# A change to a kernel

A Trainium2 kernel in raw Bass. Each change is traced through the code before it is run; then its result is given, and at the end why.

## The inputs

From the reference program:

~~~python
D_MODEL = 1024
BATCH = 1
SEQ = 512
DEPTH = 2
N_MIXERS = 4
RMS_EPS = 1e-6
LN_EPS = 1e-5
SSD_EXPAND = 2
SSD_D_INNER = SSD_EXPAND * D_MODEL
SSD_HEAD_DIM = 64
SSD_N_HEADS = SSD_D_INNER // SSD_HEAD_DIM
SSD_N_GROUPS = 8
SSD_HEADS_PER_GROUP = SSD_N_HEADS // SSD_N_GROUPS
SSD_D_STATE = 128
SSD_CONV = 4
SSD_CHUNK = 128
SSD_BC_DIM = SSD_N_GROUPS * SSD_D_STATE
SSD_CONV_DIM = SSD_D_INNER + 2 * SSD_BC_DIM
SSD_IN_DIM = SSD_D_INNER + SSD_CONV_DIM + SSD_N_HEADS
CONF_WIDTH = D_MODEL
CONF_KERNEL = 31
LRU_WIDTH = 1280
LRU_BLOCK = 256
LRU_N_BLOCKS = LRU_WIDTH // LRU_BLOCK
LRU_CONV = 4
LRU_C = 8.0
SGU_CHUNK = 128
SGU_FFN = 4 * D_MODEL
SGU_HALF = SGU_FFN // 2
SGU_GROUPS = 8
SGU_GROUP_DIM = SGU_HALF // SGU_GROUPS
FFN_HIDDEN = 2816
FFN_CONV = 3
_first_inputs = first_inputs
_narrow_inputs = first_inputs
DEPTH_2 = 1
MEM_LEN = 256
MLA_HEADS = 8
QK_NOPE = 64
QK_ROPE = 32
V_HEAD = 64
Q_LORA = 256
KV_LORA = 256
ROPE_THETA = 10000.0
Q_BLOCK = 128
S5_GROUP_CH = 16
def setup_inputs(seed=0):
    out = dict(first_inputs(seed))
    for name, value in second_inputs(seed + 1).items():
        if name != "x":
            out[name + "_2"] = value
    return out
def setup_inputs(seed=0):
    import zlib
    import numpy as np
    out = dict(_drawn_inputs(seed))
    spreads = {}
    factors = {}
    for name, (base, spread) in spreads.items():
        noise = np.random.default_rng([zlib.crc32(name.encode()), seed]).standard_normal(out[name].shape)
        drawn = base * np.exp(spread * noise) if base else spread * noise
        out[name] = __import__('jax').numpy.asarray(drawn.astype(out[name].dtype))
    for name, factor in factors.items():
        out[name] = (out[name] * factor).astype(out[name].dtype)
    return out
~~~

## The kernel

This version passes the check below. Parts that the changes do not touch are left out, as marked.

~~~python
from contextlib import ExitStack
import numpy as np
import concourse.bass as bass
from concourse import mybir
F32 = mybir.dt.float32
F32R = mybir.dt.float32r
BF16 = mybir.dt.bfloat16
I32 = mybir.dt.int32
ALU = mybir.AluOpType
ACT = mybir.ActivationFunctionType
AX = mybir.AxisListType
P = 128
T = 512
D = 1024
NK = D // P
TC = T // P
NSLOT = 2
NBANK = 4
SLOT = 8 * 512
PAD = 3
D_INNER, HEADS, CONV_DIM = 2048, 32, 4096
FFN, FFN_TILES = 2816, 22
CONF_TAPS = 31
# ... lines 24 to 30 left out
class Count:
    def __init__(self, start=0):
        self.s, self.dyn, self.per, self.s0 = start, 0, 0, 0
    @property
    def v(self):
        return self.s + self.dyn
    def inc(self, k=1):
        self.s += k
    def enter(self, i, per):
        self.s0, self.per, self.dyn = self.s, per, i * per
    def leave(self, n):
        assert self.s - self.s0 == self.per, (self.s - self.s0, self.per)
        self.s, self.dyn = self.s0 + n * self.per, 0
def at(ap, i):
    return ap[:, i, :] if isinstance(i, int) else ap[:, bass.ds(i, 1), :].squeeze(1)
def col(ap, i):
    return ap[:, i:i + 1] if isinstance(i, int) else ap[:, bass.ds(i, 1)]
# ... lines 48 to 80 left out
def build(nc, A, out):
    ctx = ExitStack()
    with ctx:
# ... lines 84 to 89 left out
        def sem(name):
            return ctx.enter_context(nc.semaphore(name))
# ... lines 92 to 101 left out
        par.add("dw_w", A["b_dw_w"][0].rearrange("k (n p) -> (k n) p", p=P))
        for name in ("dw_b", "ln_g", "ln_b", "pw2_b"):
            par.add(name, rows_of(A["b_" + name][0]))
        for name in ("q_norm_g", "kv_norm_g", "s5_d", "ln1_g", "ln1_b", "mem_ln_g", "mem_ln_b", "ln2_g", "ln2_b"):
            par.add(name, rows_of(A[name + "_2"][0]))
        for name in ("s5_a_re", "s5_a_im"):
            par.add(name, A[name + "_2"][0].rearrange("(n two) p -> n (two p)", two=2))
        NPB = par.blocks
        NPB_TILES = -(-NPB // 4)
        ident = sb("ident", [P, P])
        ones = sb("ones", [P, P])
        tri = sb("tri", [P, P])
        stri = sb("stri", [P, P])
        kc = sb("kc", [P, 4])
        pcol = sb("pcol", [P, NPB * P])
        hT = sb("hT", [P, NK, T])
        uT, uT_r = sb2("uT", [P, NK, T])
        sq, sq_r = sb2("sq", [P, NK, T])
        wring, wlo = zip(*[sb2(f"wring{r}", [P, SLOT]) for r in range(NSLOT)])
# ... lines 121 to 127 stand in the diff
            n = int(np.prod(shape))
            if dt == BF16:
                n = (n + 1) // 2
            a = top[0]
            top[0] += n
            assert top[0] <= ARENA, (top[0], ARENA)
            ap = arena[:, a:a + n]
            if dt != F32:
                ap = ap.bitcast(dt)
            if len(shape) == 2:
                ap = ap.rearrange("p (a b) -> p a b", b=shape[1])
            elif len(shape) == 3:
                ap = ap.rearrange("p (a b c) -> p a b c", b=shape[1], c=shape[2])
            return ap
        def carve_r(*shape):
            a = top[0]
            ap = carve(*shape)
            r = arena_r[:, a:top[0]]
            return ap, r if len(shape) == 1 else r.rearrange("p (a b) -> p a b", b=shape[1])
        def pcols(name, i, n=1):
            return cols(pcol, par.base[name] + i, n)
        def pc(name, i=0):
            return col(pcol, par.base[name] + i)
        tp = [ctx.enter_context(nc.psum_tensor(f"tp{i}", [P, T], F32)) for i in range(NBANK)]
        mp = [ctx.enter_context(nc.psum_tensor(f"mp{i}", [P, T], F32)) for i in range(4)]
        w_ready = [sem(f"w_ready{r}") for r in range(NSLOT)]
        tile_done = sem("tile_done")
        tile_evac = sem("tile_evac")
# ... lines 156 to 165 left out
        dve_chain = sem("dve_chain")
# ... lines 167 to 177 left out
        top[0] = 0
# ... lines 179 to 203 left out
        top[0] = ARENA - NSLOT * SLOT
        flat = lambda b: b[:].rearrange("p a b -> p (a b)")
        whi = [carve_r(SLOT) for _ in range(NSLOT)]
        wdhi = [(flat(uT), flat(uT_r)), (flat(sq), flat(sq_r))]
        u_lo, u_hi = (uT, uT_r), (sq, sq_r)
        h_lo = (hT, uT_r)
        top[0] = NBANK * T + 16 * T
        yhi = carve_r(16, T)
        top[0] = NBANK * T
        y_lo = carve_r(16, T)
        top[0] = NBANK * T
        ffa = carve(FFN_TILES, T)
        sgate = [carve(T) for _ in range(2)]
        ffhi = carve_r(FFN_TILES, T)
        top[0] = NBANK * T
        ff_lo = carve_r(FFN_TILES, T)
        top[0] = NBANK * T
        hg = carve(NK, T + CONF_TAPS - 1)
        glu_a = [carve(T) for _ in range(2)]
        glu_b = [carve(T) for _ in range(2)]
# ... lines 224 to 229 stand in the diff
        hq = carve(2, T)
        hkv = carve(2, T)
        us, us_r = carve_r(4, T)
        cosT = carve(T)
        sinT = carve(T)
        kro = carve(T)
        krr = carve(T)
        sc_consts = carve(4 + 64)
        second_top = top[0]
        posi = carve(T, dt=I32)
        ang = carve(T)
        turns = carve(T)
        wkr = carve(NK, 64)
        assert top[0] <= ARENA - NSLOT * SLOT
        top[0] = second_top
# ... lines 245 to 256 left out
        wuq = uT[:, 0:3, :].rearrange("p a b -> p (a b)").rearrange("p (k n) -> p k n", n=768)
        wrot = uT[:, 3, :].rearrange("p (k h n) -> p k h n", k=2, n=32)
        wukv = uT[:, 4:8, :].rearrange("p a b -> p (a b)").rearrange("p (k n) -> p k n", n=1024)
        S5T = 16
        top[0] = second_top
# ... lines 262 to 281 left out
        ct5 = [uT[:, k, :] for k in range(2)]
        st5 = [uT[:, 2 + k, :] for k in range(2)]
        pr5 = [uT[:, 4 + k, :] for k in range(4)]
        top[0] = ARENA - 4 * T
        us_hi, us_lo = carve_r(4, T), (us, us_r)
        top[0] = ARENA - NK * T
        gm_hi, gm_lo = carve_r(NK, T), (gm, gm_r)
        top[0] = NBANK * T
# ... lines 290 to 306 left out
        top[0] = 0
        wgu = (wring[0], wring[1], flat(uT), flat(sq))
# ... lines 309 to 342 left out
        top[0] = 0
# ... lines 344 to 349 left out
        top[0] = 0
# ... lines 351 to 379 left out
            "actturned",
            "actT",
            "down",
            "y0", "y1",
            "scattered",
        )}
        gathered = [sem(f"gathered{b}") for b in range(2)]
        fin_in = sem("fin_in")
        fin_ready = sem("fin_ready")
        var_ready, rs_ready = sem("var_ready"), sem("rs_ready")
        wait_taken = sem("wait_taken")
        moe_row = sem("moe_row")
        moe_again = sem("moe_again")
        block = ctx.enter_context(nc.Block())
        GPER = {"pe": 13, "act": 15, "dve": 20}
# ... lines 395 to 400 stand in the diff
        dend_ready = sem("dend_ready")
        def phase_end(eng, me, ph):
            ph.inc()
            eng.drain().then_inc(done[me], 1)
            for other in done:
                if other != me:
                    eng.wait_ge(done[other], ph.v)
        @block.sync
        def _(sp):
            tiles = Count()
            state = {"slots": 0, "last": 0}
            def slot(n_tiles, parts):
                r = state["slots"] % NSLOT
                if state["slots"] >= NSLOT:
                    sp.wait_ge(tile_done, tiles.v - state["last"])
                for dst, src in parts(wring[r]):
                    sp.dma_start(dst, src).then_inc(w_ready[r], 16)
                state["slots"] += 1
                state["last"] = n_tiles
                tiles.inc(n_tiles)
            def loop(n, slots_per, tiles_per, body):
                sp.wait_ge(tile_done, tiles.s - state["last"])
                state["last"] = tiles_per // slots_per
                s0 = state["slots"]
# ... lines 425 to 428 left out
                state["slots"] = s0 + n * slots_per
            def thirds(w, k, c0, n):
                def parts(ring):
# ... lines 432 to 435 left out
                    return [(dst[:, a:b, :], src[:, a:b, :]) for a, b in zip(cuts, cuts[1:])]
# ... lines 437 to 520 left out
            def quarter(w, k, c0, n):
                def parts(ring):
# ... lines 523 to 525 left out
                    return [(dst[:, :, a:b], src[:, :, a:b]) for a, b in zip(cuts, cuts[1:])]
# ... lines 527 to 538 left out
            for two in range(2):
                half = slice(64 * two, 64 * two + 64)
# ... lines 541 to 599 left out
            with sp.Else():
                sp.nop()
# ... lines 602 to 613 left out
        def _(pool):
            ph = Count()
            chain = Count()
            def link(ins):
                chain.inc()
                ins.then_inc(pool_chain, 1)
                pool.wait_ge(pool_chain, chain.v)
# ... lines 621 to 647 left out
            for n in range(2 * TC):
                before = TOK_TILES + 2 * n if n < TC else RES_TILES + 2 * (n - TC)
                pool.wait_ge(tile_evac, before + 2)
# ... lines 651 to 660 left out
            def m_gather(n, b, q):
                wait(moe["conv"], n + 1)
                wait(moe["turned"], n - 1)
                pool.nop().then_inc(wait_taken, 1)
                G.indirect_dma_start(out=xe[b], out_offset=None, in_=xtab,
                                     in_offset=bass.IndirectOffsetOnAxis(ap=sidx[q], axis=0)).then_inc(gathered[b], 16)
            def m_scatter(n, b, q):
# ... lines 668 to 670 left out
                pool.nop().then_inc(wait_taken, 1)
# ... lines 672 to 696 left out
            with pool.Else():
                pool.nop()
# ... lines 699 to 701 left out
        def _(pe):
            ph = Count()
            tiles = Count()
            slots = Count()
            nsq, nstat = Count(), Count()
            nw, nx = Count(), Count()
            def slot_wait():
                r = slots.s % NSLOT
                pe.wait_ge(w_ready[r], 48 * (slots.s // NSLOT + 1) + 48 // NSLOT * slots.dyn)
                slots.inc()
# ... lines 712 to 716 left out
            def tile(mms, lo=0, hi=P, n=T):
                b = tp[tiles.s % NBANK]
                if tiles.s >= NBANK:
                    pe.wait_ge(tile_evac, tiles.v - NBANK + 1)
# ... lines 721 to 724 left out
            def turn(srcs):
                b = tp[tiles.s % NBANK]
                if tiles.s >= NBANK:
                    pe.wait_ge(tile_evac, tiles.v - NBANK + 1)
                for k, src in enumerate(srcs):
                    m = src.shape[0]
                    n = src.shape[1]
                    ins = nc.tensor.transpose(b[0:n, k * P:k * P + m], src, ident[0:m, 0:m])
# ... lines 733 to 739 left out
            def proj_split(k, xhi, x, hi, order, fresh=False, each=None):
                r = slots.s % NSLOT
                slots.inc()
                n = len(order) * P
                parts = [b[:, 0:k * n].rearrange("p (k n) -> p k n", n=n) for b in (hi[r][1], wlo[r])]
                xparts = (xhi[1], x[1])
                for t, m in enumerate(order):
                    b = tp[tiles.s % NBANK]
                    pe.wait_ge(tile_evac, tiles.v - NBANK + 1)
                    for kk in range(k):
                        if t == 0 and kk in (0, -(-k // 2)):
                            pe.wait_ge(wlo_ready, nw.v + 1)
                            nw.inc()
                        if t == 0 and fresh:
                            pe.wait_ge(xlo_ready, nx.s + kk + 1)
                        for q, (wp, xp) in enumerate(((0, 0), (0, 1), (1, 0))):
                            ins = nc.tensor.matmul(b[:], parts[wp][:, kk, m * P:(m + 1) * P], xparts[xp][:, kk, :],
                                                   start=kk == 0 and q == 0, stop=kk == k - 1 and q == 2)
                    ins.then_inc(tile_done, 1)
                    tiles.inc()
                    if each is not None:
                        each(t)
            def proj_pairs(xs):
                w = slot_wait()[:, :].rearrange("p (k n) -> p k n", n=512)
                for m in (0, 2, 1, 3):
                    tile([(w[:, kk, m * P:(m + 1) * P], xs[:, kk, :]) for kk in range(NK)])
# ... lines 766 to 780 left out
            def ssd_group(g, b, feed):
# ... lines 782 to 784 left out
                for ct in range(2):
                    for c in range(TC):
                        ins = nc.tensor.transpose(mp[ct][:, c * P:(c + 1) * P], xg[b][:, ct, c * P:(c + 1) * P], ident[:])
                    ins.then_inc(core["pe"], 1)
                for c in range(TC):
                    ins = nc.tensor.transpose(mp[2][:, c * P:(c + 1) * P], bg[b][:, c * P:(c + 1) * P], ident[:])
                ins.then_inc(core["pe"], 1)
                for c in range(TC):
                    s = slice(c * P, (c + 1) * P)
# ... lines 794 to 809 left out
                for ct in range(2):
                    for c in range(TC):
                        s = slice(c * P, (c + 1) * P)
# ... lines 813 to 829 left out
            def project_group():
                w = slot_wait()[:, :].rearrange("p (k n) -> p k n", n=512)
                for m in range(4):
                    tile([(w[:, k, m * P:(m + 1) * P], uT[:, k, :]) for k in range(NK)])
            pe.wait_ge(misc_in, 16 * 5)
            for c in range(TC):
                for k in range(NK):
                    ins = nc.tensor.matmul(mp[0][:, c * HEADS:(c + 1) * HEADS], uT[:, k, c * P:(c + 1) * P], wdt[:, k, :],
# ... lines 838 to 850 left out
            pe.nop().then_inc(core["pe"], GPER["pe"])
            with pe.Fori(0, 3) as i:
                tiles.enter(i, 8)
                slots.enter(i, 2)
# ... lines 855 to 857 left out
            slots.leave(3)
# ... lines 859 to 861 left out
            for s in range(4):
                proj_split(NK, u_hi, u_lo, whi, range(4), fresh=s == 0, each=lambda m: y_square(4 * s + m - 2) if 4 * s + m >= 2 else None)
            nx.inc(NK)
# ... lines 865 to 868 left out
            for s in range(4):
                proj_split(16, yhi, y_lo, whi, range(2), fresh=s == 0)
            nx.inc(16)
            phase_end(pe, "pe", ph)
            def ffn():
                sum_squares(NK, sq, 0)
                phase_end(pe, "pe", ph)
                with pe.Fori(0, 5) as i:
                    tiles.enter(i, 8)
                    slots.enter(i, 2)
                    nw.enter(i, 4)
                    proj_split(NK, u_hi, u_lo, whi, (0, 2, 1, 3), fresh=True)
                    proj_split(NK, u_hi, u_lo, whi, (0, 2, 1, 3))
                tiles.leave(5)
                slots.leave(5)
                nw.leave(5)
                nx.inc(NK)
                proj_split(NK, u_hi, u_lo, whi, (0, 2, 1, 3))
                phase_end(pe, "pe", ph)
                with pe.Fori(0, 2) as i:
                    tiles.enter(i, 4)
                    slots.enter(i, 4)
                    nw.enter(i, 8)
                    for q in range(4):
                        proj_split(FFN_TILES, ffhi, ff_lo, wdhi, range(1), fresh=q == 0)
                tiles.leave(2)
                slots.leave(2)
                nw.leave(2)
                nx.inc(FFN_TILES)
                phase_end(pe, "pe", ph)
# ... lines 899 to 906 stand in the diff
            for s in range(2):
                proj_split(NK, u_hi, u_lo, whi, range(4), fresh=s == 0)
            nx.inc(NK)
            phase_end(pe, "pe", ph)
            ffn()
            sum_squares(NK, sq, 0)
            phase_end(pe, "pe", ph)
            proj_split(NK, u_hi, h_lo, whi, range(4), fresh=True)
            nx.inc(NK)
            pe.wait_ge(in2, 16 * 5)
            for half in range(2):
                tile([(wkr[:, k, 32 * half:32 * half + 32], hT[:, k, :]) for k in range(NK)], lo=64, hi=96)
            for s in range(5):
                proj_split(NK, u_hi, h_lo, whi, range(4))
            phase_end(pe, "pe", ph)
# ... lines 922 to 925 left out
            def head_proj(h):
# ... lines 927 to 930 left out
                pe.wait_ge(tile_evac, tiles.v - NBANK + 1)
# ... lines 932 to 937 left out
            def attention(s, n_items, per_head, blocks, q, k, v, o, probs, turned, before):
                for n in range(n_items + 3):
# ... lines 940 to 946 left out
                    if 0 <= m < n_items:
# ... lines 948 to 950 left out
                        for j in range(blocks(m)):
                            ins = nc.tensor.transpose(mp[2][:, j * P:(j + 1) * P], probs[m % 3][:, j * P:(j + 1) * P], ident[:])
# ... lines 953 to 986 left out
            for j in range(S5T + 1):
                if j < S5T:
                    q, r = j // 4, slice(32 * (j % 4), 32 * (j % 4) + 32)
                    for b in (btr, bti):
                        tile([(b[r, q, :], us[r, q, :])])
                if j >= 1:
                    m = j - 1
                    q, r = m // 4, slice(32 * (m % 4), 32 * (m % 4) + 32)
# ... lines 995 to 1000 left out
            for s in range(2):
                proj_split(4, us_hi, us_lo, wdhi, (4, 0, 5, 1, 6, 2, 7, 3), fresh=s == 0)
            nx.inc(4)
            phase_end(pe, "pe", ph)
            for s in range(2):
                proj_split(NK, gm_hi, gm_lo, wdhi, range(4), fresh=s == 0)
            nx.inc(NK)
# ... lines 1008 to 1033 left out
            layer_norm(NK, hT, uT)
# ... lines 1035 to 1044 left out
            proj_pairs(hT)
            pe.wait_ge(glu_ready, 2 + 2 * FFN_TILES + 8 + 8 + 2)
            proj(2, sact, 8)
            assert tiles.s == RES_TILES
# ... lines 1049 to 1072 left out
            def m_turn(n, b, g_value):
                pe.wait_ge(gathered[b], g_value)
                wait(moe["xT"], n)
                for k in range(NK):
                    ins = nc.tensor.transpose(tp[2 + k // 4][:, (k % 4) * P:(k % 4 + 1) * P], xe[b][:, k * P:(k + 1) * P], ident[:])
# ... lines 1078 to 1086 left out
            def m_actturn(n):
                wait(moe["act"], n + 1)
                wait(moe["actT"], n)
                for k in range(2):
                    ins = nc.tensor.transpose(mp[0][:, k * P:(k + 1) * P], actE[:, k * P:(k + 1) * P], ident[:])
# ... lines 1092 to 1135 left out
            with pe.Else():
                pe.nop()
# ... lines 1138 to 1140 left out
        def _(act):
            ph = Count()
            tiles = Count()
            nsq, nstat, nstd = Count(), Count(), Count()
            nconv, nsilu, nxc, nln, nglu = Count(), Count(), Count(), Count(), Count()
            chain = Count()
            def link(ins):
                chain.inc()
                ins.then_inc(act_chain, 1)
                act.wait_ge(act_chain, chain.v)
            def take(dst, func=ACT.Copy, bias=None, lo=0, hi=P, n=T, scale=1.0):
# ... lines 1152 to 1154 left out
                nc.scalar.activation(dst, b[lo:hi, 0:n], func, scale=scale, **kw).then_inc(tile_evac, 1)
                tiles.inc()
            def take_raw(func=ACT.Copy, bias=None):
# ... lines 1158 to 1161 left out
            slots = Count(8)
            def split_half(r, hi, a, b):
                nc.scalar.activation(hi[r][1][:, a:b], wring[r][:, a:b], ACT.Copy).then_inc(whi_ready, 1)
            def slot_in():
                r = slots.s % NSLOT
                act.wait_ge(w_ready[r], 48 * (slots.s // NSLOT + 1) + 48 // NSLOT * slots.dyn)
                slots.inc()
                return r
            def split_weight(hi, k, n):
                r = slot_in()
                for a, b in halves(k, n):
                    split_half(r, hi, a, b)
            def split_x(x, hi, ks):
                for kk in ks:
                    nc.scalar.activation(hi[1][:, kk, :], x[0][:, kk, :], ACT.Copy).then_inc(xhi_ready, 1)
            def split_both(hi, k, n, x, xhi):
                r = slot_in()
                half = -(-k // 2)
                for (a, b), ks in zip(halves(k, n), (range(half), range(half, k))):
                    split_half(r, hi, a, b)
                    split_x(x, xhi, ks)
# ... lines 1183 to 1186 left out
            def root(bank, width, eps, n=T):
                act.wait_ge(stat_ready, nstat.v + 1)
                nc.scalar.activation(std[:, 0:n], mp[bank][:, 0:n], ACT.Sqrt, scale=1.0 / width, bias=kc[:, eps:eps + 1])\
# ... lines 1190 to 1203 left out
            def ssd_rows(g, js):
                for j in js:
                    nc.scalar.activation(acsm[j % 2][0:HEADS, :], acsT[0:HEADS, :], ACT.Copy,
                                         scale=col(ident[0:HEADS, :], 4 * g + j)).then_inc(core["act"], 1)
            def ssd_group(g, b, feed):
# ... lines 1209 to 1211 left out
                for ct in range(2):
# ... lines 1213 to 1215 left out
                    nc.scalar.activation(dst, src, ACT.Copy).then_inc(core["act"], 1)
                act.wait_ge(core["pe"], pe0 + 3)
                nc.scalar.activation(btk, mp[2][:].rearrange("p (c n) -> p c n", n=P), ACT.Copy).then_inc(core["act"], 1)
# ... lines 1219 to 1245 left out
            def take_group(g, b, first=False):
                if not first:
# ... lines 1248 to 1256 left out
            act.nop().then_inc(core["act"], GPER["act"])
            act.nop().then_inc(silu_ready, NBANK)
            take_group(0, 0, first=True)
# ... lines 1260 to 1269 left out
            split_both(whi, NK, 512, u_lo, u_hi)
            for m in range(16 + 1):
                if m < 16:
                    take_raw(ACT.Silu)
                if m % 4 == 2:
                    split_weight(whi, *((NK, 512) if m < 12 else (16, 256)))
# ... lines 1276 to 1283 left out
            nc.scalar.activation(std[:], mp[0][:], ACT.Sqrt, scale=1.0 / D_INNER, bias=kc[:, 0:1]).then_inc(std_ready, 1)
            phase_end(act, "act", ph)
            split_x(y_lo, yhi, range(16))
            for m in range(NK):
                take_raw()
                if m % 2 == 0:
                    split_weight(whi, *((16, 256) if m < 6 else (NK, 512)))
            phase_end(act, "act", ph)
            def ffn():
# ... lines 1293 to 1295 left out
                def pair(p):
# ... lines 1297 to 1299 left out
                    act.wait_ge(glu_ready, nglu.v + 1)
                    nc.scalar.activation(sgate[p % 2][:], acc[(2 * p) % NBANK][:], ACT.Silu).then_inc(silu_ready, 1)
                    nglu.inc()
                    nsilu.inc()
                split_x(u_lo, u_hi, range(NK))
                with act.Fori(0, 5) as i:
                    tiles.enter(i, 8), nconv.enter(i, 8), nsilu.enter(i, 4), nglu.enter(i, 4), slots.enter(i, 2)
                    for p in range(4):
                        pair(p)
                        if p % 2 == 0:
                            split_weight(whi, NK, 512)
                tiles.leave(5), nconv.leave(5), nsilu.leave(5), nglu.leave(5), slots.leave(5)
                for p in range(2):
                    pair(p)
                phase_end(act, "act", ph)
                split_both(wdhi, FFN_TILES, P, ff_lo, ffhi)
                for m in range(NK):
                    if m + 1 < NK:
                        split_weight(wdhi, FFN_TILES, P)
                    take_raw()
                phase_end(act, "act", ph)
            ffn()
# ... lines 1322 to 1334 stand in the diff
            split_x(u_lo, u_hi, range(NK))
            for m in range(NK):
                take_raw(ACT.Identity, bias=pc("pw2_b", m))
                if m % 4 == 1:
                    split_weight(whi, NK, 512)
            phase_end(act, "act", ph)
            ffn()
            squares(NK, hT, sq)
            root(0, D, 0)
            phase_end(act, "act", ph)
            split_both(whi, NK, 512, h_lo, u_hi)
            for n, dst in enumerate((hq[:, 0, :], hq[:, 1, :], hkv[:, 0, :], hkv[:, 1, :])):
                take(dst)
                if n == 1:
                    split_weight(whi, NK, 512)
            take(kro[64:96, :], lo=64, hi=96)
            take(krr[64:96, :], lo=64, hi=96)
            for n in range(4 + 2 * NK):
# ... lines 1353 to 1356 left out
                if n % 4 == 1 and n < 16:
                    split_weight(whi, NK, 512)
# ... lines 1359 to 1368 left out
            def head_take(h):
# ... lines 1370 to 1378 left out
                nc.scalar.activation(kh[b][64:96, :], kro[64:96, :], ACT.Copy).then_inc(sin_ready, 1)
            def attention(s, n_items, blocks, scale, probs, turned, nmx, rsm, after):
                for n in range(n_items + 2):
                    if n < n_items:
                        act.wait_ge(s["masked"], n + 1)
                        p = probs[n % 3][:, 0:blocks(n) * P]
                        nc.scalar.activation(p, p, ACT.Exp, scale=scale, bias=nmx[:, n:n + 1],
# ... lines 1386 to 1388 left out
                    if m >= 0:
# ... lines 1390 to 1392 left out
                        nc.scalar.activation(turned[m % 2][:, 0:blocks(m) * P], mp[2][:, 0:blocks(m) * P], ACT.Copy)\
# ... lines 1394 to 1404 left out
            act.nop().then_inc(s5_a, 1)
# ... lines 1406 to 1414 left out
            take(ctn.rearrange("p a b -> p (a b)"), scale=-1.0)
            take(cti.rearrange("p a b -> p (a b)"), scale=-1.0)
            phase_end(act, "act", ph)
            for j in range(S5T):
                act.wait_ge(s5_ph, 2 * j + 1)
                nc.scalar.activation(st5[j % 2], st5[j % 2], ACT.Sin, scale=TWO_PI_DOWN).then_inc(sin_ready, 1)
                act.wait_ge(s5_ph, 2 * j + 2)
                nc.scalar.activation(ct5[j % 2], ct5[j % 2], ACT.Sin, scale=TWO_PI_DOWN).then_inc(sin_ready, 1)
# ... lines 1423 to 1431 left out
            slots.inc()
            split_both(wdhi, 4, 1024, us_lo, us_hi)
            for m in range(NK):
                act.wait_ge(glu_ready, nglu.v + 1)
                take(zr[m % 2], ACT.Sigmoid)
                take_raw()
                nglu.inc()
                if m % 4 == 1:
                    split_weight(wdhi, *((4, 1024) if m < 4 else (NK, 512)))
            phase_end(act, "act", ph)
            split_x(gm_lo, gm_hi, range(NK))
            for m in range(NK):
                take_raw()
                if m == 1:
                    split_weight(wdhi, NK, 512)
            phase_end(act, "act", ph)
            layer_norm(NK, xc, gs, hT, ACT.Identity, lambda kk: pc("ln1_b", kk))
# ... lines 1449 to 1452 left out
            layer_norm(NK, memc, memq, mT, ACT.Identity, lambda kk: pc("mem_ln_b", kk), n=256)
# ... lines 1454 to 1466 left out
            layer_norm(NK, xc, uT, hT, ACT.Identity, lambda kk: pc("ln2_b", kk))
# ... lines 1468 to 1477 left out
            for j in range(2):
                act.wait_ge(glu_ready, nglu.v + 1)
                take(ssil[j], ACT.Silu)
                take_raw()
                nglu.inc()
# ... lines 1483 to 1494 left out
            def m_xT(n, b):
                wait(moe["turned"], n + 1)
                wait(moe["gu"], n - 1)
                for half in range(2):
                    ins = nc.scalar.activation(xeT[b][:, 4 * half:4 * half + 4, :],
                                               tp[2 + half][:].rearrange("p (k n) -> p k n", n=P), ACT.Copy)
                ins.then_inc(moe["xT"], 1)
            def m_actT(n):
                wait(moe["actturned"], n + 1)
                wait(moe["down"], n)
                nc.scalar.activation(actET, mp[0][:, 0:256].rearrange("p (k n) -> p k n", n=P), ACT.Copy).then_inc(moe["actT"], 1)
            def m_y0(n, b):
                wait(moe["down"], n + 1)
                wait(moe["scattered"], 16 * n - 16)
                nc.scalar.activation(ye[b][:, 0:512], mp[2][:], ACT.Copy).then_inc(moe["y0"], 1)
# ... lines 1510 to 1534 left out
            with act.Else():
                act.nop()
# ... lines 1537 to 1542 left out
        def _(dve):
            ph = Count()
            chain = Count()
            tiles = Count()
            nconv, nsilu, nstat, nstd, nglu = Count(), Count(), Count(), Count(), Count()
            V = nc.vector
            def link(ins):
                chain.inc()
                ins.then_inc(dve_chain, 1)
                dve.wait_ge(dve_chain, chain.v)
            slots = Count(8)
            nw, nx = Count(), Count()
            def split_half(r, hi, a, b):
                dve.wait_ge(whi_ready, nw.v + 1)
                V.tensor_tensor(wlo[r][:, a:b], wring[r][:, a:b], hi[r][1][:, a:b].bitcast(F32), ALU.subtract).then_inc(wlo_ready, 1)
                nw.inc()
            def split_weight(hi, k, n):
                r = slots.s % NSLOT
                slots.inc()
                for a, b in halves(k, n):
                    split_half(r, hi, a, b)
            def split_x(x, hi, ks):
                for kk in ks:
                    dve.wait_ge(xhi_ready, nx.v + 1)
                    V.tensor_tensor(x[1][:, kk, :], x[0][:, kk, :], hi[1][:, kk, :].bitcast(F32), ALU.subtract).then_inc(xlo_ready, 1)
                    nx.inc()
            def split_both(hi, k, n, x, xhi):
                r = slots.s % NSLOT
                slots.inc()
                half = -(-k // 2)
                for (a, b), ks in zip(halves(k, n), (range(half), range(half, k))):
                    split_half(r, hi, a, b)
                    split_x(x, xhi, ks)
            def norm_scale(k, src, dst, gain, last=None, n=T):
# ... lines 1577 to 1579 left out
                for kk in range(k):
                    ins = V.scalar_tensor_tensor(dst[:, kk, :], src[:, kk, :], gain(kk), rinv[:, 0:n], ALU.mult, ALU.mult)
                    if last is not None:
                        ins.then_inc(last, 1)
            def layer_norm(k, src, centred, gain, n=T):
# ... lines 1585 to 1587 left out
                for kk in range(k):
                    V.tensor_tensor(centred[:, kk, :], src[:, kk, :], rinv[:, 0:n], ALU.subtract).then_inc(xc_ready, 1)
                nstat.inc()
                norm_scale(k, centred, centred, gain, last=ln_ready, n=n)
            def convolve(taps, w, bias, dst):
                r = raw[tiles.s % NBANK]
                dve.wait_ge(tile_evac, tiles.v + 1)
# ... lines 1595 to 1602 left out
            def residual(m, scale=None):
                r = raw[tiles.s % NBANK][:, PAD:PAD + T]
                dve.wait_ge(tile_evac, tiles.v + 1)
                h = at(hT, m)
                if scale is None:
                    ins = V.tensor_tensor(h, h, r, ALU.add)
                else:
                    ins = V.scalar_tensor_tensor(h, h, scale, r, ALU.mult, ALU.add)
# ... lines 1611 to 1613 left out
            def conv_group(g):
                for q in range(4):
                    c = 2 * g + q if q < 2 else (16 + g if q == 2 else 24 + g)
                    dve.wait_ge(silu_ready, nsilu.v + 1)
                    convolve(4, lambda t: pc("a_conv_w", 32 * t + c), pc("a_conv_b", c), acc[q][:])
                    nsilu.inc()
            def ssd_group(g, b, feed):
# ... lines 1621 to 1636 left out
                for j in range(4):
                    dve.wait_ge(core["act"], act0 + (6, 9, 12, 14)[j])
                    for c in range(TC):
                        s = slice(c * P, (c + 1) * P)
                        ins = V.tensor_scalar(sg[j][:, s], mp[j % 2][:, s], col(acs, c * HEADS + 4 * g + j), 0.0,
                                              ALU.subtract, ALU.min)
# ... lines 1643 to 1649 left out
                for c in (1, 2):
                    dve.wait_ge(core["dve"], (g + 1) * GPER["dve"] + 15 + c)
                    for j in range(4):
                        s = slice(64 * j, 64 * j + 64)
# ... lines 1654 to 1658 left out
                for ct in range(2):
                    dve.wait_ge(core["pe"], pe0 + 12 + ct)
                    V.scalar_tensor_tensor(at(yT, 2 * g + ct), xg[b][:, ct, :], col(dskc, 2 * g + ct), mp[ct][:],
# ... lines 1662 to 1664 left out
            dve.nop().then_inc(conv_ready, NBANK)
# ... lines 1666 to 1668 left out
            norm_scale(NK, hT, uT, lambda k: pc("norm_mix", k))
# ... lines 1670 to 1673 left out
            for c in range(TC):
                s = slice(c * HEADS, (c + 1) * HEADS)
# ... lines 1676 to 1683 left out
            for c in range(TC):
                s = slice(c * HEADS, (c + 1) * HEADS)
# ... lines 1686 to 1691 left out
            V.tensor_tensor(dend, mp[2][:, 0:P], acs, ALU.subtract).then_inc(dend_ready, 1)
# ... lines 1693 to 1695 left out
            dve.nop().then_inc(core["dve"], GPER["dve"])
            conv_group(0)
            with dve.Fori(0, 3) as i:
                tiles.enter(i, 8), nconv.enter(i, 8), nsilu.enter(i, 8)
                chain.enter(i, 24)
                ssd_group(2 * i, 0, lambda: conv_group(2 * i + 1))
                ssd_group(2 * i + 1, 1, lambda: conv_group(2 * i + 2))
            tiles.leave(3), nconv.leave(3), nsilu.leave(3), chain.leave(3)
# ... lines 1704 to 1706 left out
            split_both(whi, NK, 512, u_lo, u_hi)
            for m in range(16):
                if m % 4 == 2:
                    split_weight(whi, *((NK, 512) if m < 12 else (16, 256)))
                dve.wait_ge(tile_evac, tiles.v + 1)
# ... lines 1712 to 1716 left out
            norm_scale(16, yT, yT, lambda k: pc("a_norm", k))
            phase_end(dve, "dve", ph)
            split_x(y_lo, yhi, range(16))
            for m in range(NK):
                residual(m)
                if m % 2 == 0:
                    split_weight(whi, *((16, 256) if m < 6 else (NK, 512)))
            phase_end(dve, "dve", ph)
            def ffn(layer):
                nstat.inc()
                norm_scale(NK, hT, uT, lambda k: pc("norm_ffn", layer * NK + k))
                phase_end(dve, "dve", ph)
                def pair(p, b):
                    for half in range(2):
# ... lines 1731 to 1733 left out
                        convolve(3, lambda t: pc("f_conv_w", (layer * 3 + t) * 2 * FFN_TILES + c),
                                 pc("f_conv_b", layer * 2 * FFN_TILES + c), acc[(2 * b + half) % NBANK][:])
                    dve.wait_ge(silu_ready, NBANK + nsilu.v + 1)
                    nsilu.inc()
                    nglu.inc()
                    dve.wait_ge(conv_ready, NBANK + nconv.v)
                    V.tensor_tensor(at(ffa, p), sgate[b % 2][:], acc[(2 * b + 1) % NBANK][:], ALU.mult).then_inc(glu_ready, 1)
                split_x(u_lo, u_hi, range(NK))
                with dve.Fori(0, 5) as i:
                    tiles.enter(i, 8), nconv.enter(i, 8), nsilu.enter(i, 4), chain.enter(i, 16), nglu.enter(i, 4)
                    slots.enter(i, 2), nw.enter(i, 4)
                    for p in range(4):
                        pair(4 * i + p, p)
                        if p % 2 == 0:
                            split_weight(whi, NK, 512)
                tiles.leave(5), nconv.leave(5), nsilu.leave(5), chain.leave(5), nglu.leave(5), slots.leave(5), nw.leave(5)
                for p in range(2):
                    pair(20 + p, p)
                phase_end(dve, "dve", ph)
                split_both(wdhi, FFN_TILES, P, ff_lo, ffhi)
                for m in range(NK):
                    if m + 1 < NK:
                        split_weight(wdhi, FFN_TILES, P)
                    residual(m)
                phase_end(dve, "dve", ph)
            dve.nop().then_inc(glu_ready, 2)
            ffn(0)
            nstat.inc()
            norm_scale(NK, hT, uT, lambda k: pc("norm_mix", NK + k))
# ... lines 1763 to 1789 stand in the diff
            split_x(u_lo, u_hi, range(NK))
            for m in range(NK):
                residual(m)
                if m % 4 == 1:
                    split_weight(whi, NK, 512)
            phase_end(dve, "dve", ph)
            ffn(1)
            nstat.inc()
            norm_scale(NK, hT, hT, lambda k: pc("norm_final", k))
            phase_end(dve, "dve", ph)
            tiles.inc(4 + 2 + 20)
            def reduce_angle(r, a, n, shift):
                link(V.tensor_scalar(n, a, 1.0 / TWO_PI, shift, ALU.mult, ALU.add))
                link(V.tensor_scalar(n, n, ROUND, ROUND, ALU.add, ALU.subtract))
                link(V.scalar_tensor_tensor(r, n, -TWO_PI_HI, a, ALU.mult, ALU.add))
                link(V.scalar_tensor_tensor(r, n, -TWO_PI_LO, r, ALU.mult, ALU.add))
                if shift:
                    link(V.tensor_scalar(r, r, shift * TWO_PI, None, ALU.add))
                return V.tensor_scalar(r, r, PI_BELOW, -PI_BELOW, ALU.min, ALU.max)
            rot = slice(64, 96)
            split_both(whi, NK, 512, h_lo, u_hi)
# ... lines 1811 to 1813 left out
            for _ in range(5):
                split_weight(whi, NK, 512)
            phase_end(dve, "dve", ph)
            nstat.inc()
            norm_scale(2, hq, hq, lambda k: pc("q_norm_g", k))
# ... lines 1819 to 1827 left out
            norm_scale(2, hkv, hkv, lambda k: pc("kv_norm_g", k))
# ... lines 1829 to 1837 left out
            def attention(s, n_items, per_head, blocks, causal, scale, probs, mx, nmx, rsm, rrc, out_tile, after):
                for n in range(n_items + 1):
                    if n < n_items:
# ... lines 1841 to 1853 left out
                        V.tensor_scalar(nmx[:, n:n + 1], mx[:, n:n + 1], -scale, None, ALU.mult).then_inc(s["masked"], 1)
# ... lines 1855 to 1872 left out
            for m in range(NK):
                r = raw[tiles.s % NBANK][:, PAD:PAD + T]
                dve.wait_ge(tile_evac, tiles.v + 1)
# ... lines 1876 to 1880 left out
            are, aim = pcols("s5_a_re", 0, S5T), pcols("s5_a_im", 0, S5T)
# ... lines 1882 to 1902 left out
            link(V.tensor_tensor(S(11), S(11), S(12), ALU.subtract))
# ... lines 1904 to 1907 left out
            for dst, a, b, op in ((bda, bre, bim, ALU.subtract), (bdb, bim, bre, ALU.add)):
                link(V.tensor_tensor(btmp, b, wide(11), ALU.mult))
                link(V.tensor_tensor(y5.rearrange("p (a b) -> p a b", b=32)[:, :, 0:16], a, wide(10), ALU.mult))
                for two in range(2):
                    half = slice(64 * two, 64 * two + 64)
# ... lines 1913 to 1921 left out
            def phases(j):
                dsts = ((st5[j % 2], 0.0), (ct5[j % 2], 0.25))
                for n, (dst, shift) in enumerate(dsts):
                    ins = V.tensor_scalar(wtb[n], iot, S(5)[:, j:j + 1], shift, ALU.mult, ALU.add)
                yield ins
                for n, (dst, shift) in enumerate(dsts):
                    ins = V.tensor_scalar(dst, wtb[n], ROUND, ROUND, ALU.add, ALU.subtract)
                yield ins
                for n, (dst, shift) in enumerate(dsts):
                    ins = V.tensor_tensor(dst, wtb[n], dst, ALU.subtract).then_inc(s5_ph, 1)
# ... lines 1932 to 1936 left out
            for j in range(S5T):
# ... lines 1938 to 1941 left out
                dve.wait_ge(tile_evac, tiles.v + 2)
# ... lines 1943 to 1949 left out
                ins = V.tensor_tensor(zr[1], zr[1], t5, ALU.subtract)
# ... lines 1951 to 1966 left out
            for q in range(4):
                V.scalar_tensor_tensor(us[:, q, :], us[:, q, :], pc("s5_d", q), mp[q][:], ALU.mult, ALU.add).then_inc(s5_cat, 1)
            phase_end(dve, "dve", ph)
            slots.inc()
            split_both(wdhi, 4, 1024, us_lo, us_hi)
            for m in range(NK):
                dve.wait_ge(tile_evac, tiles.v + 2)
# ... lines 1974 to 1977 left out
                nglu.inc()
                b = zr[m % 2]
                link(V.tensor_tensor(b, b, r, ALU.mult))
                dve.nop().then_inc(conv_ready, 1)
                link(V.tensor_tensor(b, b, gs[:, m, :], ALU.mult))
                V.tensor_tensor(gm[:, m, :], gm[:, m, :], b, ALU.add).then_inc(glu_ready, 1)
                if m % 4 == 1:
                    split_weight(wdhi, *((4, 1024) if m < 4 else (NK, 512)))
            phase_end(dve, "dve", ph)
            split_x(gm_lo, gm_hi, range(NK))
            for m in range(NK):
                residual(m, ALPHA)
                if m == 1:
                    split_weight(wdhi, NK, 512)
            phase_end(dve, "dve", ph)
            layer_norm(NK, hT, xc, lambda k: pc("ln1_g", k))
# ... lines 1994 to 2045 left out
            for j in range(2):
                dve.wait_ge(tile_evac, tiles.v + 2)
# ... lines 2048 to 2053 left out
                dve.nop().then_inc(conv_ready, 1)
                dve.nop().then_inc(glu_ready, 1)
            for m in range(NK):
                dve.wait_ge(tile_evac, tiles.v + 1)
# ... lines 2058 to 2123 left out
            with dve.If(crowded > CAP):
                with dve.Fori(0, 3) as bb:
                    V.tensor_scalar(slotrow, slotrow, float(CAP), None, ALU.add).then_inc(moe_row, 1)
                    dve.wait_ge(moe_row, bb + 1)
                    dve.nop().then_inc(wait_taken, 1)
# ... lines 2129 to 2165 left out
~~~

## The check

Each version is built for the chip and then run in the instruction-level simulator with its race detector on. The run must end, and the outputs must be finite and agree with the reference within bounds. A version can fail by a data race, a semaphore race, a deadlock, NaN or inf, wrong values, a read of memory that it has not written, or a refusal by the build. The simulator fills memory that was never written with NaN and refuses most reads of bytes that still belong to an earlier tile.

## Change 1, to the kernel above

~~~diff
--- before.py
+++ after.py
@@ -121,7 +121,7 @@
         raw = [sb(f"raw{r}", [P, PAD + T]) for r in range(NBANK)]
         std = sb("std", [P, T])
         rinv = sb("rinv", [P, T])
-        ARENA = 27900
+        ARENA = 28080
         arena, arena_r = sb2("arena", [P, ARENA])
         top = [0]
         def carve(*shape, dt=F32, at_=None):
@@ -224,6 +224,17 @@
         cv = carve(NK, T)
         xc = sq
         lnsq = carve(NK, T)
+        HGW = T + CONF_TAPS - 1
+        cvb = [carve(T) for _ in range(2)]
+        hghi = [carve_r(HGW) for _ in range(2)]
+        top[0] -= 2 * HGW + 2 * T + NK * T
+        DIAGS = 10
+        dghi, dglo = [list(d) for d in zip(*[(carve_r(P), carve_r(P)) for _ in range(DIAGS)])]
+        hglo = [carve_r(HGW) for _ in range(2)]
+        tapc_hi = carve_r(CONF_TAPS * NK)
+        tapc_lo = carve(CONF_TAPS * NK)
+        assert top[0] <= ARENA - NSLOT * SLOT
+        PE_TAPS = [11] * (NK - 1) + [16]
         top[0] = NBANK * T
         gm, gm_r = carve_r(NK, T)
         gs = carve(NK, T)
@@ -395,6 +406,9 @@
         core = {e: sem(f"ssd_core_{e}") for e in GPER}
         ysq_used = sem("ysq_used")
         glu_ready = sem("glu_ready")
+        hghi_ready, hglo_ready = sem("hghi_ready"), sem("hglo_ready")
+        tapc_ready, diag_ready, tap_used = sem("tapc_ready"), sem("diag_ready"), sem("tap_used")
+        conv_done, conv_taken = sem("conv_done"), sem("conv_taken")
         negabs_ready = sem("negabs_ready")
         softplus_ready = sem("softplus_ready")
         dA_ready = sem("dA_ready")
@@ -899,8 +913,32 @@
             ffn()
             sum_squares(NK, sq, 0)
             phase_end(pe, "pe", ph)
+            taps_done = Count()
+            def conv_taps(j):
+                pe.wait_ge(hglo_ready, j + 1)
+                if j >= 2:
+                    pe.wait_ge(conv_taken, j - 1)
+                for n in range(PE_TAPS[j]):
+                    back = CONF_TAPS - 1 - n
+                    d = taps_done.s % DIAGS
+                    pe.wait_ge(diag_ready, 2 * taps_done.s + 2)
+                    shift = slice(CONF_TAPS - 1 - back, CONF_TAPS - 1 - back + T)
+                    xh, xl = hghi[j % 2][1][:, shift], hglo[j % 2][1][:, shift]
+                    first, last = n == 0, n == PE_TAPS[j] - 1
+                    nc.tensor.matmul(mp[2 + j % 2][:], dghi[d][1], xh, start=first, stop=False)
+                    nc.tensor.matmul(mp[2 + j % 2][:], dghi[d][1], xl, start=False, stop=False)
+                    ins = nc.tensor.matmul(mp[2 + j % 2][:], dglo[d][1], xh, start=False, stop=last)
+                    ins.then_inc(tap_used, 1)
+                    taps_done.inc()
+                pe.nop().then_inc(conv_done, 1)
+            def conv_between(s, t):
+                j = 2 * s + t // 2 - 1
+                if t % 2 == 1 and j >= 0:
+                    conv_taps(j)
             for s in range(4):
-                proj_pairs(uT)
+                proj_split(NK, u_hi, u_lo, whi, (0, 2, 1, 3), fresh=s == 0, each=lambda t: conv_between(s, t))
+            nx.inc(NK)
+            conv_taps(NK - 1)
             phase_end(pe, "pe", ph)
             layer_norm(NK, cv, lnsq)
             phase_end(pe, "pe", ph)
@@ -1322,13 +1360,31 @@
             squares(NK, hT, sq)
             root(0, D, 0)
             phase_end(act, "act", ph)
+            split_both(whi, NK, 512, u_lo, u_hi)
+            nc.scalar.activation(tapc_hi[1], pcols("dw_w", 0, CONF_TAPS * NK), ACT.Copy).then_inc(tapc_ready, 1)
+            split_weight(whi, NK, 512)
+            act.wait_ge(tapc_ready, 2)
+            tap = 0
             for j in range(NK):
                 act.wait_ge(glu_ready, nglu.v + 1)
                 take(glu_a[j % 2][:], ACT.Identity, bias=pc("pw1_b", j))
                 take(glu_b[j % 2][:], ACT.Sigmoid, bias=pc("pw1_b", NK + j))
                 nglu.inc()
-            phase_end(act, "act", ph)
-            slots.inc(4)
+                act.wait_ge(glu_ready, nglu.v + 2)
+                if j >= 2:
+                    act.wait_ge(conv_done, j - 1)
+                nc.scalar.activation(hghi[j % 2][1], hg[:, j, :], ACT.Copy).then_inc(hghi_ready, 1)
+                if j in (1, 3):
+                    split_weight(whi, NK, 512)
+                for n in range(PE_TAPS[j]):
+                    if tap >= DIAGS:
+                        act.wait_ge(tap_used, tap - DIAGS + 1)
+                    c = n * NK + j
+                    nc.scalar.activation(dghi[tap % DIAGS][1], ident[:], ACT.Copy,
+                                         scale=col(tapc_hi[1].bitcast(F32), c)).then_inc(diag_ready, 1)
+                    nc.scalar.activation(dglo[tap % DIAGS][1], ident[:], ACT.Copy, scale=col(tapc_lo, c)).then_inc(diag_ready, 1)
+                    tap += 1
+            phase_end(act, "act", ph)
             split_weight(whi, NK, 512)
             layer_norm(NK, xc, lnsq, uT, ACT.Silu, lambda kk: pc("ln_b", kk))
             phase_end(act, "act", ph)
@@ -1763,27 +1819,45 @@
             for k in range(NK):
                 V.memset(hg[:, k, 0:CONF_TAPS - 1], 0.0)
             phase_end(dve, "dve", ph)
-            for j0 in range(0, NK, 2):
-                pair = (j0, j0 + 1)
-                for j in pair:
-                    dve.wait_ge(tile_evac, tiles.v + 2)
-                    tiles.inc(2)
-                    V.tensor_tensor(hg[:, j, CONF_TAPS - 1:], glu_a[j % 2][:], glu_b[j % 2][:], ALU.mult).then_inc(glu_ready, 1)
-                    nglu.inc()
+            split_both(whi, NK, 512, u_lo, u_hi)
+            dve.wait_ge(tapc_ready, 1)
+            V.tensor_tensor(tapc_lo, pcols("dw_w", 0, CONF_TAPS * NK), tapc_hi[1].bitcast(F32), ALU.subtract).then_inc(tapc_ready, 1)
+            split_weight(whi, NK, 512)
+            def add_taps(j):
+                dve.wait_ge(conv_done, j + 1)
+                link(V.tensor_tensor(cv[:, j, :], cv[:, j, :], cvb[j % 2], ALU.add))
+                V.tensor_tensor(cv[:, j, :], cv[:, j, :], mp[2 + j % 2][:], ALU.add).then_inc(conv_taken, 1)
+            for j in range(NK):
+                dve.wait_ge(tile_evac, tiles.v + 2)
+                tiles.inc(2)
+                V.tensor_tensor(hg[:, j, CONF_TAPS - 1:], glu_a[j % 2][:], glu_b[j % 2][:], ALU.mult).then_inc(glu_ready, 1)
+                nglu.inc()
                 dve.wait_ge(glu_ready, 2 + nglu.v)
-                for t in range(CONF_TAPS):
-                    for j in pair:
-                        x = hg[:, j, CONF_TAPS - 1 - t:CONF_TAPS - 1 - t + T]
-                        w = pc("dw_w", (CONF_TAPS - 1 - t) * NK + j)
-                        if t == 0:
-                            ins = V.tensor_scalar(cv[:, j, :], x, w, pc("dw_b", j), ALU.mult, ALU.add)
-                        else:
-                            dve.wait_ge(dve_chain, chain.v - 1)
-                            ins = V.scalar_tensor_tensor(cv[:, j, :], x, w, cv[:, j, :], ALU.mult, ALU.add)
-                        ins.then_inc(dve_chain, 1)
-                        chain.inc()
-            phase_end(dve, "dve", ph)
-            slots.inc(4)
+                for t in range(CONF_TAPS - PE_TAPS[j]):
+                    part = cv[:, j, :] if t % 2 == 0 else cvb[j % 2]
+                    x = hg[:, j, CONF_TAPS - 1 - t:CONF_TAPS - 1 - t + T]
+                    w = pc("dw_w", (CONF_TAPS - 1 - t) * NK + j)
+                    if t >= 2:
+                        dve.wait_ge(dve_chain, chain.v - 1)
+                        ins = V.scalar_tensor_tensor(part, x, w, part, ALU.mult, ALU.add)
+                    elif t == 0:
+                        ins = V.tensor_scalar(part, x, w, pc("dw_b", j), ALU.mult, ALU.add)
+                    else:
+                        ins = V.tensor_scalar(part, x, w, None, ALU.mult)
+                    ins.then_inc(dve_chain, 1)
+                    chain.inc()
+                    if t == 3:
+                        dve.wait_ge(hghi_ready, j + 1)
+                        if j >= 2:
+                            dve.wait_ge(conv_done, j - 1)
+                        V.tensor_tensor(hglo[j % 2][1], hg[:, j, :], hghi[j % 2][1].bitcast(F32), ALU.subtract).then_inc(hglo_ready, 1)
+                    if t == 5 and j >= 1:
+                        add_taps(j - 1)
+                if j in (1, 3):
+                    split_weight(whi, NK, 512)
+            dve.wait_ge(dve_chain, chain.v)
+            add_taps(NK - 1)
+            phase_end(dve, "dve", ph)
             split_weight(whi, NK, 512)
             layer_norm(NK, cv, xc, lambda k: pc("ln_g", k))
             phase_end(dve, "dve", ph)
~~~

### Trace

1. The hunks in order.
 - ARENA goes from 27900 to 28080 words.
 - After `lnsq`, new carves: `cvb`, `hghi`, a rewind of `top[0]`, then `dghi`/`dglo`, `hglo`, `tapc_hi`, `tapc_lo`, and `PE_TAPS`.
 - Seven new semaphores.
 - PE: `conv_taps` on mp[2] and mp[3]; `proj_pairs(uT)` becomes `proj_split` with a callback.
 - ACT: splits of weights and x, `hghi` copies, diagonal builds.
 - DVE: splits, `tapc_lo`, a shorter tap loop in two partial sums, `hglo`, `add_taps`.

2. Space. P=128, T=512, NBANK*T = 2048. `hg` takes 8*542 = 4336, to 6384. `glu_a` and `glu_b` take 2048, to 8432. `cv` takes 4096, to 12528; `lnsq` 4096, to 16624. `cvb` 1024, to 17648; `hghi` 1084, to 18732. The rewind is 1084+1024+4096 = 6204, back to 12528, the start of `lnsq`. The diagonals take 10*2*128 = 2560, to 15088; `hglo` 1084, to 16172; `tapc_hi` 248, to 16420; `tapc_lo` 248, to 16668.

3. That count puts `tapc_lo` at 16420..16668, while `cvb[0]` starts at 16624. Does the last tail overlap `cvb`? 16668 exceeds 16624 by 44 words if `lnsq` directly follows `cv` and `glu_b` directly precedes it. `cv = carve(NK, T)` is among the printed context (lines 224 to 229 in the diff); the original lines 221 to 223 are `hg`, `glu_a`, `glu_b`, so `cv` is line 224 and nothing is hidden. `xc = sq` is no carve. The start cancels anyway: relative to the start of `lnsq`, `cvb[0]` begins at 4096, and the new block ends at 2560+1084+248+248 = 4140. The overlap is 44 words: `tapc_lo` columns 204..247 share bytes with `cvb[0]` columns 0..43.

4. Check of `carve_r` widths. `carve(P)` with one dimension takes 128 words; `dghi, dglo` come from ten pairs of two calls, 20 calls, 2560. `carve(CONF_TAPS * NK)` is 31*8 = 248. `hglo` is 2*542 = 1084. The sum stands at 4140. The rewind `2 * HGW + 2 * T + NK * T` is 1084+1024+4096, exactly the two pairs plus `lnsq`. The overlap is real.

5. Which columns of `tapc_lo` are read? The ACT reads `col(tapc_lo, c)` with c = n*NK + j, n below PE_TAPS[j]. For j<7, n ≤ 10, so c ≤ 80+6 = 86. For j=7, n ≤ 15, so c ≤ 127. Columns 204..247 are never read. They are written once by the DVE subtract of the full 248 columns, before any `cvb` write.

6. Is that write ordered before the first `cvb[0]` write? The subtract incs `tapc_ready`. ACT waits `act.wait_ge(tapc_ready, 2)` before taking `glu_a`, so `tile_evac` for the first GLU tile follows it. DVE waits on `tile_evac` `tiles.v + 2` before the multiply, then on `glu_ready`; the `cvb[0]` write comes later. The write-after-write is ordered through ACT. The overlap therefore damages only unread columns.

7. Top of arena. The `whi` slots start at 28080-8192 = 19888; the assert reads 16668. `hghi` ends at 18732, below 19888, and the assert does not cover it, but the numbers do. Total SBUF for ARENA grows by 180 words, 720 bytes. The growth is small.

8. Other users of these bytes. ACT's `layer_norm(NK, xc, lnsq, uT, ...)` writes `lnsq` after `phase_end`, which drains and waits on all. The zero-fill of `hg[:, k, 0:30]` precedes the DVE phase_end; hg beyond is written by the multiply. `split_both(whi, ..., u_lo, u_hi)` writes `sq` high and `uT_r` low; `sq` is free once sum_squares ended with a phase_end. `xc = sq` is written only in the later layer_norm.

9. Weight counts. `whi_ready` advances 2 per slot, and so does `nw` on PE and DVE. The sequence is 4 slots for pw1, then one `split_weight` in the following phase for pw2, and one at m=1 beforehand replaced: the old code did slots.inc(4), then one. New ACT: split_both, split, two at j=1 and 3: four. DVE likewise. PE `proj_split` increments slots four times. ffn and later are unchanged. `nx` on PE gains 8, matching 8 `xlo_ready`. Does the first split overwrite a `whi` slot in use? Slot 2's split (j=1) follows take of 4 tiles, hence all of slot 0's matmuls; slot 3's (j=3) follows slot 1. `wlo` likewise: the DVE waits on `whi_ready`.

10. Tile order. `(0, 2, 1, 3)` matches the old pairs. Tiles 4s+t: after t=1, j=2s-1; after t=3, j=2s. At s=0,t=3 conv_taps(0) runs. `conv_taps(7)` runs last. s=0,t=1 gives j=-1, skipped.

11. Deadlock test. PE in conv_taps(0) has issued tiles 0..3. It needs `hglo_ready` 1: DVE t==3 of j=0 needs `hghi_ready` 1, which ACT gives after take of tiles 0,1 and `glu_ready`. Diagonals: ACT builds 10, then waits `tap_used` 1, which PE supplies once tiles 2,3 are issued; these need only free banks, tile_evac for tiles -2,-1 (`tiles.v - NBANK + 1`). Before conv_taps(1) at s=1,t=1, PE issues tiles 4 and 5, needing evac of tiles 0 and 1: done. Tiles 6,7 need 2,3 evacuated: ACT takes those at j=1 after j=0's 11 diagonals, which PE served. At s=1, w-low for slot 1 was split up front. At s=2, PE needs slot 2 split: ACT at j=1, after `hghi` copy, before the diagonals of j=1. But PE does conv_taps(1) at s=1,t=1, conv_taps(2) at s=1,t=3, then s=2. ACT's j=2 needs tiles 4,5: fine. DVE slot-2 split comes at the end of j=1, after add_taps(0), which needs conv_done 1. Fine. s=3 needs the j=3 split; PE does conv_taps(3) at s=2,t=1 and (4) at t=3. ACT j=4 needs tiles 8,9, issued. Closed. The sp side reloads after `tile_done`.

12. The `glu_ready` chain. It starts with an offset of 2. ACT waits `nglu.v + 1` before take; at j=0 nglu=0 needs 1, met by 2. After nglu.inc, `nglu.v + 2` =3: first multiply of this phase, provided the total is j+3. Old DVE wait `2 + nglu.v` agrees with ffn(0) counted in both. `hg` read on ACT is ordered.

13. `conv_done` is a `pe.nop().then_inc(conv_done, 1)`. The Trainium skill's PSUM page says an increment on a trailing nop is not a completion signal; the matmul may be in flight. DVE `add_taps` waits only on `conv_done, j + 1` and then reads mp[2 + j % 2]. Does anything else cover it? `tap_used` is attached to the last matmul, but only ACT waits on it, and for tap-10, not for the last one. For j=0: taps 0..10; ACT's wait on `tap_used` of 11 occurs when building tap 20, in j=1. DVE at t==5 of j=1 has waited on `hghi_ready` 2, given before ACT's j=1 diagonals. ACT's j=0 waited only for tap_used ≥ 1. So taps 1..10 are uncovered when DVE reads mp[2].

14. Would the nop's inc be ordered on this PE? The passing code has `pe.nop().then_inc(core["pe"], GPER["pe"])` as seeding and `dve.nop().then_inc(conv_ready, 1)` only after `link`, which waits for completion. Here the nop directly follows an unwaited matmul. `hghi`/`hglo` reuse at j-1 relies on the same signal: ACT overwrites `hghi[0]` at j=2 after conv_done 1.

15. Other orders. `cvb` and `cv` in add_taps(j-1) at t=5: chain waits at t=5 `chain.v - 1` cover all earlier ones of j-1, and `link` waits in full. `tapc_hi` bitcast reads and ident scale operands are SBUF and legal. HGW=542 is even. Diagonal start/stop flags form one group per bank.

16. The forecast: the numbers and counts hold, the space overlap hits dead columns, and the remaining fault is the PSUM read and operand reuse guarded by a sequencer nop. The last matmul into mp[2] has no completion edge to the DVE read, so the race detector is expected to report it, before any value comparison.

Verdict before the run: it fails with a data race (chance of passing: 17 in 100).

### Result

The version failed with a data race.

~~~text
PsumBankConflict: PSUM bank conflict (core 0): DVE READ(mp2) and the earlier PE WRITE(mp2) both use PSUM bank 6, partitions 0-31, and nothing orders them: the earlier instruction is PE instruction #3263 and engine DVE is only synchronized with PE instructions through #3233.
Prior Instruction I-3573 :  PE Matmult out=[dt.float32@mp2_set:[[512, 128], [1, 512]]] in=[dt.float32r@arena_r_set+17658:[[28080, 128], [1, 512]], dt.float32r@arena_r_set+12656:[[28080, 128], [1, 128]]] start_tensor_calc=False stop_tensor_calc=True tile_size=(128, 128) tile_position=(0, 0)  update:S[tap_used]++1
Current Instruction I-13253 : DVE TensorTensor wait:S[dve_chain]>=221 out=[dt.float32@arena_set+8432:[[28080, 128], [1, 512]]] in=[dt.float32@arena_set+8432:[[28080, 128], [1, 512]], dt.float32@mp2_set:[[512, 128], [1, 512]]] op=AluOpType.add  update:S[conv_taken]++1
~~~

## Trying a fix

Step 13 found this fault. PE #3263 is tap 10's `dglo` matmul for j=0: 17658 is `hghi[0]` plus 10. DVE's knowledge stops at #3233, thirty matmuls earlier, as `tap_used` 1 gives. `conv_done` must signal completion; a drain covers both PSUM reads and operand reuse.

~~~diff
--- before.py
+++ after.py
@@ -931,5 +931,5 @@
                     ins.then_inc(tap_used, 1)
                     taps_done.inc()
-                pe.nop().then_inc(conv_done, 1)
+                pe.drain().then_inc(conv_done, 1)
             def conv_between(s, t):
                 j = 2 * s + t // 2 - 1
~~~

The drain increments `conv_done` only after every matmul of `conv_taps(j)`, which orders `add_taps` and the rewrites of `hghi` and `hglo`. `phase_end` already signals through `drain`. Counts and space stay unchanged, and the drain needs no semaphore from another engine, so it closes no cycle. The overlap of `tapc_lo` with `cvb[0]` touches only unread columns. The remaining risk is a later fault, in the weight splits or the values, that this early stop hid. Chance of passing: 88 in 100.

The patched version passed the check.

The patched version passes, so the drain orders each column's matmuls before `add_taps`; it was not run on a chip. It cures the fault, but waits for all of PE to be idle at each column's end, where a completion increment on the last matmul, such as its `tap_used` one, would suffice. The cause's "operand reuse" and the forecast's "rewrites of `hghi` and `hglo`" were already ordered through `tap_used` and `hghi_ready`. No other printed `pe.nop()` shows this slip.

## Why change 1 failed

The Trainium skill's PSUM page decides the case: a drain waits until the engine is fully idle, while a nop's increment can fire with the matmul before it in flight. Before the change all taps ran on DVE, ordered by `dve_chain`, and no matmul wrote this sum. A chip is exposed too: an overlapping PE write and DVE read of one bank and quadrant raises `PSUM_COLLISION` and can return wrong data.

The trace in hindsight. Step 13 decided it.

Step 9 is false in "one at m=1 beforehand replaced": the split at m=1 belongs to the later loop over `m % 4 == 1`, and the change leaves it as it was. The slot counts still hold.

Step 12 is false in "at j=0 nglu=0 needs 1" and "=3": `ffn()` has already added 5*4+2 = 22, so the waits are 23 and 25, with `glu_ready` at 24 before the first product.

Step 14 is false in "`hghi`/`hglo` reuse at j-1 relies on the same signal", repeated in step 16 as "operand reuse guarded by a sequencer nop". Before the `hghi` copy of column j ≥ 2, ACT has already waited for `tap_used` 11j-10, and the reuse needs 11j-11; DVE inherits this through `hghi_ready`.

The patched version keeps the 44-word overlap of `tapc_lo` and `cvb[0]`, so the check accepts it.

To carry over. When a change signals the end of a matmul group to another engine, check that the increment sits on the last matmul or on a drain, and not on a nop behind it. Where it is on a nop, check whether some other completion wait already covers each instruction that depends on the group, be it a reader of the sum or a writer of its operands.
